# A change to a kernel

A Trainium2 kernel in raw Bass. Each change is traced through the code before it is run; then its result is given, and at the end why.

## The inputs

From the reference program:

~~~python
D_MODEL = 1024
BATCH = 1
SEQ = 1024
DEPTH = 1
GDN_HEADS = 8
GDN_HEAD_DIM = 128
GDN_WIDTH = GDN_HEADS * GDN_HEAD_DIM
GDN_CHUNK = 64
CONV_K = 5
DIL_GROUPS = ((128, 1), (512, 4), (2048, 16))
DIL_N_GROUPS = 3
DIL_HEADS_PER_GROUP = 4
DIL_HEADS = DIL_N_GROUPS * DIL_HEADS_PER_GROUP
DIL_HEAD_DIM = 128
DIL_WIDTH = DIL_HEADS * DIL_HEAD_DIM
DIL_OUT_WIDTH = DIL_HEADS_PER_GROUP * DIL_HEAD_DIM
DIL_BLOCK = 64
REL_BUCKETS = 32
REL_MAX_DIST = 1024
D_FF = 4 * D_MODEL
EPS = 1e-6
NEG = -1e30
C_QA = 0
C_KA = C_QA + GDN_WIDTH
C_VA = C_KA + GDN_WIDTH
C_ZA = C_VA + GDN_WIDTH
C_AF = C_ZA + GDN_WIDTH
C_AB = C_AF + GDN_HEADS
C_BF = C_AB + GDN_HEADS
C_BB = C_BF + GDN_HEADS
C_QB = C_BB + GDN_HEADS
C_KB = C_QB + DIL_WIDTH
C_VB = C_KB + DIL_WIDTH
C_GA = C_VB + DIL_WIDTH
C_GB = C_GA + D_MODEL
IN_COLS = C_GB + D_MODEL
CHUNK = 64
N_META = 16
D_MIX = D_MODEL
D_LRU = D_MIX // 2
D_ATT = D_MIX - D_LRU
N_ATT_HEADS = 4
ATT_VDIM = D_ATT // N_ATT_HEADS
N_LRU_BLOCKS = 8
def setup_inputs(seed=0):
    out = dict(first_inputs(seed))
    for name, value in second_inputs(seed + 1).items():
        if name != "x":
            out[name + "_2"] = value
    return out
def setup_inputs(seed=0):
    import zlib
    import numpy as np
    out = dict(_drawn_inputs(seed))
    spreads = {}
    factors = {}
    for name, (base, spread) in spreads.items():
        noise = np.random.default_rng([zlib.crc32(name.encode()), seed]).standard_normal(out[name].shape)
        drawn = base * np.exp(spread * noise) if base else spread * noise
        out[name] = __import__('jax').numpy.asarray(drawn.astype(out[name].dtype))
    for name, factor in factors.items():
        out[name] = (out[name] * factor).astype(out[name].dtype)
    return out
~~~

## The kernel

This version passes the check below. Parts that the changes do not touch are left out, as marked.

~~~python
from contextlib import ExitStack
import numpy as np
import concourse.bass as bass
from concourse import mybir
ALU = mybir.AluOpType
ACT = mybir.ActivationFunctionType
AX = mybir.AxisListType
F32 = mybir.dt.float32
F32R = mybir.dt.float32r
U8 = mybir.dt.uint8
P = 128
S = 1024
T = 1040
KT = 8
# ... lines 15 to 18 left out
SLOT = 2048
NAR = 52304
# ... lines 21 to 23 left out
    def __init__(self, nc, ctx, name, keys, step=1):
        self.sem = ctx.enter_context(nc.semaphore(name))
        self.name, self.step = name, step
        self.keys = list(keys)
        self.value = {k: step * (i + 1) for i, k in enumerate(self.keys)}
        self.n = 0
    def tick(self, key):
        assert self.n < len(self.keys) and self.keys[self.n] == key, (self.name, key, self.keys[self.n:self.n + 1])
        self.n += 1
        return self.sem, self.step
# ... lines 34 to 39 left out
    def tick(self):
        self.n += 1
        return self.sem, 1
# ... lines 43 to 46 left out
        self.do, self.seen = do, {}
    def wait_ge(self, flow, key):
        v = flow.at(key)
        if v > self.seen.get(flow.name, 0):
            self.seen[flow.name] = v
            self.do.wait_ge(flow.sem, v)
def merged(*threads):
    live = [[k, n, 0, a, b] for k, n, a, b in threads]
    order = []
    while live:
        t = min(live, key=lambda t: t[3] + (t[4] - t[3]) * (t[2] + 1) / t[1])
        order.append(t[0])
        t[2] += 1
        if t[2] == t[1]:
            live.remove(t)
    return order
def walk(order, make):
    live = {}
    for key in order:
        if key not in live:
            live[key] = make(key)
        next(live[key], None)
    for g in live.values():
        for _ in g:
            pass
def idle(n):
    for _ in range(n):
        yield
def bc(ap, *shape):
    return ap.to_broadcast(list(shape))
def view(v, shape):
    if len(shape) == 2:
        v = v.rearrange("p (a b) -> p a b", a=shape[0])
    if len(shape) == 3:
        v = v.rearrange("p (a b c) -> p a b c", a=shape[0], b=shape[1])
    return v
def program(nc, x, wst, wab, cwt, vecs, gate, relb, meta, lam, lruw, cst, onehot, rope, msk, out):
# ... lines 84 to 90 stand in the diff
                    if off:
                        c2.enter_context(nc.sbuf_tensor(f"b{off}_{n}", [P, off], F32))
                    wins[off, n] = c2.enter_context(nc.sbuf_tensor(f"r{off}_{n}", [P, n], F32R))
        ar = ctx.enter_context(nc.sbuf_tensor("ar", [P, NAR], F32))
        mk = ctx.enter_context(nc.sbuf_tensor("mk", [P, 7, 512], U8))
        ps = ctx.enter_context(nc.psum_tensor("ps", [P, 4096], F32))
        sc_g = nc.dram_tensor("sc_g", [16, 2, 512], F32, kind="Internal").ap()
        sc_o = nc.dram_tensor("sc_o", [8, P, 1024], F32, kind="Internal").ap()
# ... lines 99 to 102 left out
        def flow(name, keys, step=1):
            return Flow(nc, ctx, name, keys, step)
        def A(off, *shape):
            return view(ar[:, off:off + int(np.prod(shape))], shape)
        def R_(off, *shape):
            return view(wins[off, int(np.prod(shape))][:, :], shape)
        def bank(i, n=512):
            return ps[:, 512 * i:512 * i + n]
# ... lines 111 to 116 left out
        def stage_ends(en, name, k, left=False):
            if not left:
                stage_left(en, name, k)
            for other in ended:
# ... lines 121 to 129 stand in the diff
            sp.do.dma_start(place, wst[n]).then_inc(*f.tick(n))
        hT = A(0, KT, S)
        C0 = 16384
        ident, Um, Lm, MkF, MkB, ones = [A(C0 + 128 * i, 128) for i in range(6)]
        gates0 = C0 + 768
        gt = {n: A(gates0 + 128 * i, 8, 16) for i, n in enumerate(["g", "beta", "ngc", "gc", "egl", "dec", "negc", "egc"])}
        V0 = gates0 + 1024
# ... lines 137 to 140 left out
        R = 18432
# ... lines 142 to 270 left out
        ssq, ssk, sso, nk = [[A(o + 256 + 16 * j + 8 * i, 8) for i in range(2)] for j in range(4)]
# ... lines 272 to 316 left out
        fin_mm = flow("fin_mm", fins)
# ... lines 318 to 322 left out
        NPREP, NINV, NSCAN, NFIN = 16, 22, 3, 4
        plan = [merged((("prep", 0), 2 * NPREP, 0.0, 1.0), (("gates",), 14, 0.0, 0.9), (("bias",), 13, 0.3, 1.0))]
        for s in range(16):
            h, part = divmod(s, 2)
            threads = [(("inv", h, part), NINV, 0.0, 1.0)]
            if part == 1:
                threads.append((("scan", h, 0, 2), 2 * NSCAN, 0.5, 1.0))
            elif s >= 2:
                threads.append((("scan", h - 1, 2, 8), 6 * NSCAN, 0.0, 0.75))
            if part == 1 and s >= 3:
                threads.append((("fin", (s - 3) // 2), NFIN, 0.12, 0.48))
            if s < 14:
                threads.append((("prep%d" % part, h + 1), NPREP + 8 * (h + 1 in GATES), 0.0, 1.0))
# ... lines 336 to 342 stand in the diff
            return ap.rearrange("p (c n) -> p c n", c=4)
# ... lines 344 to 347 left out
        def q4(ap, j):
            return ap[:, 128 * j:128 * j + 128]
# ... lines 350 to 354 left out
        def mixed(base, b, j=None):
# ... lines 356 to 375 left out
        def pe_gates(t):
# ... lines 377 to 399 left out
        def pe_bank(t, f, key, projection=False):
# ... lines 401 to 503 left out
        def pe_scan(t, h, n0, n1):
# ... lines 505 to 541 left out
        def pe_fin(t, h):
# ... lines 543 to 545 left out
            for hf in range(2):
                bk = pe_bank5(t, fin_z, (h, hf))
                for j in range(4):
                    o = t.do.transpose(q4(bk, j), q4(oc[h % 2], 4 * hf + j), ident)
                o.then_inc(*fin_mm.tick((h, hf)))
                yield
        def pe_bias(t):
# ... lines 553 to 562 left out
        def pe_delta(t):
            def make(key):
# ... lines 565 to 571 stand in the diff
            tm, ga, be = gt["egc"], gt["g"], gt["beta"]
            pgv = bank(4)[:, 0:256].rearrange("p (c n) -> p c n", c=8)
# ... lines 574 to 578 left out
            a.do.activation(tm, tm, ACT.Exp, scale=-1.0).then_inc(*act_step.tick())
            a.do.activation(dtb[:, 16:32], dtb[:, 16:32], ACT.Exp).then_inc(*gate_a.tick("rate"))
            a.wait_ge(act_step, act_step.n)
            a.do.activation(tm, tm, ACT.Ln, bias=1.0).then_inc(*gate_a.tick("ln"))
            yield
            a.do.activation(be, pgv[:, :, 16:32], ACT.Exp, scale=-1.0).then_inc(*gate_a.tick("beta"))
# ... lines 585 to 588 left out
            a.do.activation(A(gates0 + 128 * 4, 128), pc[:, 128:256], ACT.Exp).then_inc(*gate_a.tick("egl"))
# ... lines 590 to 592 left out
            a.do.activation(gcT, bank(4)[:, 0:128], ACT.Copy).then_inc(*gate_a.tick("rows"))
            yield
        def act_part(a, h, s, hf, dst, scale=1.0):
            key = (h, s, hf)
            a.wait_ge(prep_mm, key)
            a.do.activation(dst[:, 512 * hf:512 * hf + 512], bank(place_of["prep_ev", key]), ACT.Copy, scale=scale).then_inc(*prep_ev.tick(key))
# ... lines 599 to 606 left out
        def act_squares(a, h, hf, s, ss, order):
            bk = bank(place_of["prep_ev", (h, s, hf)])
# ... lines 609 to 624 left out
        def act_fill(a, h):
# ... lines 626 to 630 left out
        def act_prep0(a, h):
# ... lines 632 to 715 left out
        def act_inv(a, h, part):
            k = lambda n: (h, part, n)
            before = hp[hp.index((h, part)) - 1] if (h, part) != (0, 0) else None
# ... lines 719 to 736 left out
            for n in LV:
# ... lines 738 to 740 left out
                if n < 6:
                    a.wait_ge(inv_mm, k(("XT", n)))
                    a.wait_ge(inv_dve, k(("XT", n - 1)))
                    a.do.activation(Xb, bank(3), ACT.Copy).then_inc(*inv_act.tick(k(("Xb", n))))
                    yield
                yield
        def act_scan(a, h, n0, n1):
            q = h % 2
            for n in range(n0, n1):
# ... lines 750 to 752 left out
                a.do.activation(WN, bank(6)[:, 0:256], ACT.Copy).then_inc(*scan_w.tick((h, n)))
                yield
                if n < 4:
                    a.wait_ge(scan_mm, (h, n, "o"))
                    if h >= 2:
                        a.wait_ge(fin_mm, (h - 2, 1))
# ... lines 759 to 762 left out
        def act_fin(a, h):
# ... lines 764 to 772 left out
        def act_bias(a):
            yield
            for n in range(12):
# ... lines 776 to 778 left out
                a.do.activation(trow[n % 2], bank(6 + n % 2)[:, 0:384], ACT.Copy).then_inc(*bias_row.tick(n))
                yield
        def act_delta(a):
            def make(key):
# ... lines 783 to 789 stand in the diff
            ga, tm, be = gt["g"], gt["egc"], gt["beta"]
# ... lines 791 to 818 left out
            v.do.tensor_tensor(A(gates0 + 128 * 5, 128), pc[:, 128:256], A(gates0 + 128 * 3, 128), ALU.subtract).then_inc(*gate_v.tick("dec"))
# ... lines 820 to 846 left out
        def dve_prep0(v, h):
# ... lines 848 to 850 left out
        def dve_prep1(v, h):
# ... lines 852 to 915 left out
        def dve_scan(v, h, n0, n1):
            q = h % 2
            B6, B7 = bank(6), bank(7)
            for n in range(n0, n1):
# ... lines 920 to 935 left out
                lo, hi = min(cc), max(cc)
# ... lines 937 to 948 left out
        def dve_fin(v, h):
# ... lines 950 to 955 left out
            for hf in range(2):
                v.wait_ge(fin_mm, (h, hf))
# ... lines 958 to 961 left out
        def dve_delta(v):
            def make(key):
                what, *of = key
                if what == "prep":
# ... lines 966 to 972 stand in the diff
            yield from idle(17 if h in GATES else 9)
# ... lines 974 to 978 left out
        def pool_inv(p, h, part):
            k = lambda n: (h, part, n)
            before = hp[hp.index((h, part)) - 1] if (h, part) != (0, 0) else None
            if before:
                p.wait_ge(inv_dve, (*before, "aq"))
# ... lines 984 to 992 left out
            if before:
                p.wait_ge(inv_mm, (*before, ("Y", 6)))
# ... lines 995 to 997 left out
        def pool_scan(p, h, n0, n1):
# ... lines 999 to 1015 left out
        def pool_fin(p, h):
# ... lines 1017 to 1023 left out
        def pool_delta(p):
# ... lines 1025 to 1028 left out
            o.then_inc(*filled.tick("raw"))
            def make(key):
# ... lines 1031 to 1037 stand in the diff
            yield from idle(13)
            sp.wait_ge(gate_a, "rows")
# ... lines 1040 to 1059 left out
        def sp_fill(sp, h):
            yield from sp_gate(sp, h, "g0")
            yield from sp_gate(sp, h, "g1")
        def sp_prep0(sp, h):
# ... lines 1064 to 1069 left out
        def sp_prep1(sp, h):
# ... lines 1071 to 1076 left out
        def sp_inv(sp, h, part):
# ... lines 1078 to 1082 left out
        def sp_fin(sp, h):
            yield from idle(3)
            sp.wait_ge(fin_z, (h, 1))
            sp.do.dma_start(sc_o[h], zt[h % 2]).then_inc(*o_saved[h % 2].tick(h))
            yield
        def sp_bias(sp):
# ... lines 1089 to 1093 left out
        def sp_delta(sp):
            sp.do.dma_start(oh, onehot).then_inc(*bias_in.tick("oh"))
            sp.do.dma_start(rb, relb).then_inc(*bias_in.tick("rb"))
            def make(key):
# ... lines 1098 to 1122 stand in the diff
                g, hh = divmod(n, 4)
                if g < 2:
                    src, dst = sc_t[n][127:127 + 128 * 383].rearrange("(a b) -> a b", b=383)[:, 0:256], bias[g][:, hh, :]
                else:
# ... lines 1127 to 1133 stand in the diff
            if g == 1:
                return [(r * 256 + a, n) for r in range(4) for a, n in ((0, 64), (64, 128), (192, 64))]
            return [(128 * i, 128) for i in range(8)]
        def tiles(g):
            if g == 2:
                return [(128 * i, 128 * i, 128, 0, [(i, 0, 128)]) for i in range(8)]
            L = S // DIL[g]
            res = []
            place_of = {a: (i, n) for i, (a, n) in enumerate(chunks(g))}
            for r in range(DIL[g]):
                for i in range(L // 128):
                    q0 = 128 * i
                    k0, k1 = max(q0 - 64, 0), min(q0 + 192, L)
                    parts, k = [], k0
                    while k < k1:
                        ci, n = place_of[r * L + k]
                        parts.append((ci, k - k0, n))
                        k += n
                    res.append((r * L + q0, r * L + k0, k1 - k0, k0 - (q0 - 64), parts))
            return res
# ... lines 1154 to 1162 stand in the diff
        ga_in = flow("ga_in", range(4), 16)
        tile_list = [(g, i) for g in range(3) for i in range(len(tiles(g)))]
        def tile_order(first, rest):
# ... lines 1166 to 1174 left out
        att_mm = flow("att_mm", tile_order(["s"], ["t", "u"]))
# ... lines 1176 to 1180 left out
        att_pv = flow("att_pv", [(g, i) for g, i in tile_list if len(tiles(g)[i][4]) == 2])
        att_o = flow("att_o", tile_list)
# ... lines 1183 to 1195 stand in the diff
                t.wait_ge(dil_ev, dil_keys[i - 2])
            else:
# ... lines 1198 to 1209 stand in the diff
                    yield
        def pe_qk(t, g):
            for c in range(2):
# ... lines 1213 to 1234 stand in the diff
                qo, ko, nk, bo, parts = todo[i]
                n = TN[g, i]
                SP = ps[:, 1024:2048].rearrange("p (h n) -> p h n", h=4)
                t.wait_ge(dil_ev, qk_keys(g)[-1])
# ... lines 1239 to 1245 stand in the diff
            for i in range(len(todo)):
                if i + 1 < len(todo):
                    logits(i + 1)
                yield
                qo, ko, nk, bo, parts = todo[i]
# ... lines 1251 to 1254 left out
                PT3 = PT[x_].rearrange("p (j n) -> p j n", j=8)
                t.wait_ge(att_exp, (g, i))
                if n:
                    before = tile_list[n - 1]
                    t.wait_ge(att_pa, before)
                    if before in att_pv.value:
                        t.wait_ge(att_pv, before)
# ... lines 1262 to 1264 left out
                o.then_inc(*att_mm.tick((g, i, "t")))
# ... lines 1266 to 1268 left out
                if len(parts) == 2:
                    t.wait_ge(att_pv, (g, i))
                t.wait_ge(dil_ev, v_keys(g)[-1])
                if n:
# ... lines 1273 to 1279 stand in the diff
            for key in gb_keys:
                yield from pe_cols(t, key, GB0 + key[1], key[2], key[3])
        def pe_dilated(t):
            for order in plan_dil:
# ... lines 1284 to 1290 stand in the diff
                            key = ("qk", g, c, sl, ct, hf)
                            yield from idle(2)
                            n = 512 // dil
                            dv = dstt[:, 2 * sl + ct, :].rearrange("p (r l) -> p l r", r=dil)[:, n * hf:n * hf + n, :]
                            sv = bank(dil_ev.keys.index(key) % 2).rearrange("p (l r) -> p l r", r=dil)
                            a.wait_ge(dil_mm, key)
                            if g == 0:
# ... lines 1298 to 1314 stand in the diff
                nk = todo[i][2]
                x_ = TN[g, i] % 2
                L3 = Lb[x_].rearrange("p (h n) -> p h n", h=4)[:, :, 0:nk]
                a.wait_ge(att_neg, (g, i))
                for hh in range(4):
                    o = a.do.activation(L3[:, hh, :], L3[:, hh, :], ACT.Exp, bias=nm[x_][:, hh:hh + 1], accum_out=Ob[x_][:, 516 + hh:517 + hh])
# ... lines 1321 to 1323 left out
            for i in range(len(todo)):
# ... lines 1325 to 1328 left out
                parts = todo[i][4]
# ... lines 1330 to 1332 left out
                PT3 = PT[x_].rearrange("p (j n) -> p j n", j=8)
                a.wait_ge(att_mm, (g, i, "t"))
                if wide(parts):
                    a.do.activation(PT3[:, 0:4, :], T3[:, 0:4, :], ACT.Copy).then_inc(*att_pa.tick((g, i)))
                else:
# ... lines 1338 to 1340 left out
                    a.do.activation(ov, iv_, ACT.Copy).then_inc(*att_pa.tick((g, i)))
                yield
                a.wait_ge(att_mm, (g, i, "u"))
                if n >= 2:
                    a.wait_ge(att_saved[x_], tile_list[n - 2])
                a.do.activation(Ob[x_][:, 0:512], bank(6), ACT.Copy).then_inc(*att_o.tick((g, i)))
                yield
        def act_gb(a, _):
            for i, key in enumerate(gb_keys):
                yield from idle(2)
                a.wait_ge(dil_mm, key)
                a.wait_ge(att_mm, (1, 7, "u"))
# ... lines 1353 to 1358 stand in the diff
        def dve_att(v, g):
            todo = tiles(g)
            def logits(i):
                qo, ko, nk, bo, parts = todo[i]
                n = TN[g, i]
                x_ = n % 2
                SP = ps[:, 1024:2048].rearrange("p (h n) -> p h n", h=4)
# ... lines 1366 to 1368 left out
                v.wait_ge(att_mm, (g, i, "s"))
                if n >= 2:
                    v.wait_ge(att_mm, (*tile_list[n - 2], "t"))
                v.do.tensor_tensor(L3, SP[:, :, 0:nk], bias[g][:, :, bo:bo + nk], ALU.add).then_inc(*att_sum.tick((g, i)))
# ... lines 1373 to 1377 left out
                v.do.tensor_scalar(nm[x_], O[:, 512:516], -1.0, None, ALU.mult).then_inc(*att_neg.tick((g, i)))
            logits(0)
            yield
            for i in range(len(todo)):
# ... lines 1382 to 1385 left out
                parts = todo[i][4]
                x_ = TN[g, i] % 2
                T3 = ps[:, 2048:3072].rearrange("p (j n) -> p j n", j=8)
                PT3 = PT[x_].rearrange("p (j n) -> p j n", j=8)
                if len(parts) == 2:
                    v.wait_ge(att_mm, (g, i, "t"))
                    if wide(parts):
                        v.do.tensor_copy(PT3[:, 4:8, :], T3[:, 4:8, :]).then_inc(*att_pv.tick((g, i)))
                    else:
                        m = parts[1][2]
                        ov = PT[x_].rearrange("p (h j n) -> p h j n", h=4, j=2)[0:m, :, 1, :]
                        iv_ = ps[0:m, 2048:3072].rearrange("p (h j n) -> p h j n", h=4, j=2)[:, :, 1, :]
                        v.wait_ge(att_pa, (g, i))
# ... lines 1399 to 1419 stand in the diff
            yield
            for i, (qo, *_) in enumerate(tiles(g)):
                yield from idle(3)
                x_ = TN[g, i] % 2
                r, l = divmod(qo, L)
                s0 = r + dil * l
                sp.wait_ge(att_o, (g, i))
                sp.wait_ge(att_exp, (g, i))
                sp.do.dma_start(sc_b[g][s0:s0 + dil * 127 + 1:dil, :], Ob[x_]).then_inc(*att_saved[x_].tick((g, i)))
                yield
        def sp_gb(sp, _):
            sp.wait_ge(gate_saved[0], gate_parts[-2])
            sp.wait_ge(gate_saved[1], gate_parts[-1])
# ... lines 1433 to 1454 stand in the diff
        cb_in = flow("cb_in", range(3), 16)
# ... lines 1456 to 1475 left out
        def pe_br(t, sec):
            src, nk = ((oT, 8), (obT, 4))[sec]
            for cb in range(4):
                n = (BA0, BB0)[sec] + cb
                place, f = w_slot(n)
                bv = view(place, (8, 256))
                for ct in range(2):
                    for hf in range(2):
                        k = (sec, cb, ct, hf)
                        hs = slice(512 * hf, 512 * hf + 512)
# ... lines 1486 to 1488 left out
                        if sec:
                            t.wait_ge(obT_set, 7)
# ... lines 1491 to 1496 stand in the diff
        def pe_cb(t):
# ... lines 1498 to 1511 left out
        def act_cb(a):
# ... lines 1513 to 1517 left out
            for i in range(8):
                yield
                a.wait_ge(cb_mm, i)
                a.do.activation(obT[:, :, 128 * i:128 * i + 128], bank(7).rearrange("p (j n) -> p j n", j=4), ACT.Copy).then_inc(*obT_set.tick(i))
# ... lines 1522 to 1525 left out
        def dve_cb(v):
# ... lines 1527 to 1533 left out
            for g in range(3):
                v.do.tensor_tensor(m[g], m[g], M4, ALU.subtract).then_inc(*cb_exp_in.tick(g))
# ... lines 1536 to 1563 left out
        def dve_br0(v):
            for k in br_keys[:16]:
                _, cb, ct, hf = k
# ... lines 1567 to 1571 left out
        def dve_branches(v):
            walk(plan_br, lambda key: dve_cb(v) if key[0] == "cb" else dve_br0(v))
            for k in br_keys[16:]:
                _, cb, ct, hf = k
# ... lines 1576 to 1587 left out
                sc = CBt[2][:, i, 512:516].rearrange("p (h n) -> p h n", n=1).to_broadcast([P, 4, 128])
                p.do.tensor_tensor(u, u, sc, ALU.mult).then_inc(*cb_u2.tick(i))
# ... lines 1590 to 1599 stand in the diff
                g_, f = gate_piece(k)
                if i >= 3:
# ... lines 1602 to 1622 left out
        h2 = (R_(0, 8, 1024), R_(39488, 8, 1024))
        WO0 = 50
        i8 = range(8)
        i8h = [(i, hf) for i in i8 for hf in range(2)]
        rows_mm = flow("rows_mm", [(i, cb) for i in i8 for cb in range(4)])
        rows_ev = flow("rows_ev", rows_mm.keys)
        row_in = flow("row_in", ["lnpost", "lnmlp", "meta", "lnmlppost", "nw2", "fnorm"], 16)
# ... lines 1630 to 1636 stand in the diff
                for hf in range(2):
                    if i:
                        t.wait_ge(turned_lo, ("h2", i - 1, hf))
                    for j in range(4):
                        kt = 4 * hf + j
                        o = t.do.transpose(q4(bank(4 + hf), j), JKn[:, 128 * kt:128 * kt + 128], ident)
                    o.then_inc(*turned.tick(("h2", i, hf)))
            for i in range(8):
                for cb in range(4):
                    place, f = w_slot(WO0 + cb)
                    wv = view(place, (8, 256))
# ... lines 1648 to 1661 left out
        def act_rows(a):
            def highs(i):
                for hf in range(2):
                    a.wait_ge(turned, ("h2", i, hf))
                    a.do.activation(h2[0][:, 4 * hf:4 * hf + 4, 128 * i:128 * i + 128], bank(4 + hf).rearrange("p (j n) -> p j n", j=4), ACT.Copy).then_inc(*turned_hi.tick(("h2", i, hf)))
            for i in range(8):
                y = YT[i % 2]
                for cb in range(4):
# ... lines 1670 to 1672 left out
                    a.do.activation(y[:, 256 * cb:256 * cb + 256], bank(cb, 256), ACT.Copy, scale=0.5).then_inc(*rows_ev.tick((i, cb)))
# ... lines 1674 to 1684 left out
        def dve_rows(v):
            def lows(i):
                sl = slice(128 * i, 128 * i + 128)
                for hf in range(2):
                    v.wait_ge(turned_hi, ("h2", i, hf))
                    v.do.tensor_tensor(h2[1][:, 4 * hf:4 * hf + 4, sl], bank(4 + hf).rearrange("p (j n) -> p j n", j=4), h2[0][:, 4 * hf:4 * hf + 4, sl].bitcast(F32), ALU.subtract).then_inc(*turned_lo.tick(("h2", i, hf)))
# ... lines 1691 to 1705 left out
                v.do.tensor_scalar(s1, s1, 1.0 / 1024, EPS, ALU.mult, ALU.add).then_inc(*norm_eps.tick(("h2", i)))
                v.wait_ge(row_in, "lnmlp")
                v.wait_ge(norm_pow, ("h2", i))
                v.do.scalar_tensor_tensor(out=JKn, in0=x1[:, i, :], scalar=s1, in1=mrow, op0=ALU.mult, op1=ALU.mult).then_inc(*norm_out.tick(("h2", i)))
# ... lines 1710 to 1715 left out
                p.do.tensor_tensor(st4[:, 8 + i:9 + i], st4[:, 8 + i:9 + i], mh_t, ALU.pow).then_inc(*norm_pow.tick(("h2", i)))
# ... lines 1717 to 1756 left out
        def mm3(t, o, l, r, first, last):
            t.do.matmul(o, l[0], r[0], start=first, stop=False)
            t.do.matmul(o, l[0], r[1], start=False, stop=False)
            return t.do.matmul(o, l[1], r[0], start=False, stop=last)
# ... lines 1761 to 1764 left out
        FT = [A(26624 + 512 * i, 512) for i in range(4)]
# ... lines 1766 to 1774 left out
        FFJ = {("ff1", 0): 0}
# ... lines 1776 to 1785 left out
        for (what, c), j in FFJ.items():
# ... lines 1787 to 1939 left out
                    v.do.tensor_tensor(fT[c % 2][1][:, ct, hs], ft, fT[c % 2][0][:, ct, hs].bitcast(F32), ALU.subtract).then_inc(*ff1_dve.tick(("lo", *k)))
# ... lines 1941 to 2065 left out
        PIECES = ((0, 16, 0), (16, 512, 0), (528, 512, 512))
# ... lines 2067 to 2076 left out
        PJV = 42
        for (what, ct), j in PJ.items():
            last_use[j] = pj_mm, (what, ct + 1, 2)
        for sl in range(2):
# ... lines 2081 to 2087 left out
        for key in plan_lru:
# ... lines 2089 to 2123 left out
        def pe_cols3(t, what, ct0, ns, after=None):
# ... lines 2125 to 2794 left out
def constants():
# ... lines 2796 to 2809 left out
    for g, dil in enumerate((1, 4, 8)):
# ... lines 2811 to 2818 left out
    inv = np.power(f(500000.0), -np.arange(0, 16, 2, dtype=f) / f(16)).astype(f)
# ... lines 2820 to 2829 left out
def stream(inp):
# ... lines 2831 to 2840 left out
    qb, kb, vb = 4128, 4128 + 1536, 4128 + 3072
    ga = vb + 1536
    gates = [ga + 256 * j for j in range(8)]
    for h in range(8):
        if 1 <= h <= 4:
            s.append(cols(w_in, gates[h - 1]))
        s.append(cols(w_in, 128 * h, 1024 + 128 * h))
# ... lines 2848 to 2855 stand in the diff
        s.append(cols(w_in, gates[j]))
    for j in range(4):
        s.append(cols(inp["w_branch_a"][0], 256 * j))
    for j in range(4):
        s.append(cols(inp["w_branch_b"][0], 256 * j))
# ... lines 2861 to 2874 left out
def kernel(**inputs):
# ... lines 2876 to 2880 left out
    def put(name, a):
        a = np.ascontiguousarray(a)
        arrays[name] = a
        return nc.dram_tensor(name, a.shape, mybir.dt.from_np(a.dtype), kind="ExternalInput").ap()
# ... lines 2885 to 2911 left out
~~~

## The check

Each version is built for the chip and then run in the instruction-level simulator with its race detector on. The run must end, and the outputs must be finite and agree with the reference within bounds. A version can fail by a data race, a semaphore race, a deadlock, NaN or inf, wrong values, a read of memory that it has not written, or a refusal by the build. The simulator fills memory that was never written with NaN and refuses most reads of bytes that still belong to an earlier tile.

## Change 1, to the kernel above

~~~diff
--- before.py
+++ after.py
@@ -84,7 +84,7 @@
     with ExitStack() as ctx:
         wins = {}
         for off, n in ([(0, 8192), (39488, 8192), (51776, 128), (51904, 128)] + [(1024 * i, 1024) for i in range(8)]
-                       + [(39488 + 1024 * i, 1024) for i in range(8)] + [(SLOT * i, SLOT) for i in (6, 7, 13, 14, 15, 16, 17, 18)]
+                       + [(39488 + 1024 * i, 1024) for i in range(8)] + [(SLOT * i, SLOT) for i in (4, 5, 6, 7, 13, 14, 15, 16, 17, 18)]
                        + [(30720 + SLOT * i, SLOT) for i in range(4)] + [(39488 + SLOT * i, SLOT) for i in range(4)] + [(8192, 1024), (9216, 1024)] + [(47680, SLOT), (49728, SLOT)]):
             if (off, n) not in wins:
                 with ExitStack() as c2:
@@ -121,9 +121,12 @@
                 if other != name:
                     en.wait_ge(ended[other], k)
         NW, W2 = 102, 54
+        NS, QK0, VW0, GB0 = 26, (22, 30, 36), (26, 28, 34), 40
         w_loaded = [flow(f"w_loaded{i}", [n for n in range(NW) if (n % 4 if n < W2 else n % 2) == i], 16) for i in range(4)]
         def w_slot(n):
             i = n % 4 if n < W2 else n % 2
+            if NS <= n < GB0 + 2:
+                return A(8192 + 2 * SLOT * (1 - n % 2), SLOT), w_loaded[i]
             return A(49728 if n == W2 else 8192 + SLOT * i, SLOT), w_loaded[i]
         def w_load(sp, n):
             place, f = w_slot(n)
@@ -336,7 +339,7 @@
             else:
                 threads.append((("fill", 8 + part), 16, 0.0, 1.0))
             plan.append(merged(*threads))
-        plan.append(merged((("scan", 7, 2, 8), 6 * NSCAN, 0.0, 0.3), (("fin", 7), NFIN, 0.32, 0.5), (("qk", 0), 33, 0.0, 1.0)))
+        plan.append(merged((("scan", 7, 2, 8), 6 * NSCAN, 0.0, 0.3), (("fin", 7), NFIN, 0.32, 0.5), (("qk", 0), 33, 0.0, 1.0), (("split",), 5, 0.6, 0.97)))
         def col(n, c, d, h):
             return gt[n][:, POS[c], d * 8 + h:d * 8 + h + 1]
         def four(ap):
@@ -565,7 +568,7 @@
                 what, *of = key
                 if what == "prep":
                     return both(pe_prep0(t, 0), pe_prep1(t, 0))
-                return {"gates": pe_gates, "prep0": pe_prep0, "prep1": pe_prep1, "inv": pe_inv, "scan": pe_scan, "fin": pe_fin, "bias": pe_bias, "qk": pe_qk, "fill": pe_fill}[what](t, *of)
+                return {"gates": pe_gates, "prep0": pe_prep0, "prep1": pe_prep1, "inv": pe_inv, "scan": pe_scan, "fin": pe_fin, "bias": pe_bias, "qk": pe_qk, "fill": pe_fill, "split": lambda t: idle(1)}[what](t, *of)
             for order in plan:
                 walk(order, make)
         def act_gates(a):
@@ -783,7 +786,7 @@
                 what, *of = key
                 if what == "prep":
                     return both(act_prep0(a, 0), act_prep1(a, 0))
-                return {"gates": act_gates, "prep0": act_prep0, "prep1": act_prep1, "inv": act_inv, "scan": act_scan, "fin": act_fin, "bias": act_bias, "qk": act_qk, "fill": act_fill}[what](a, *of)
+                return {"gates": act_gates, "prep0": act_prep0, "prep1": act_prep1, "inv": act_inv, "scan": act_scan, "fin": act_fin, "bias": act_bias, "qk": act_qk, "fill": act_fill, "split": act_h_split}[what](a, *of)
             for order in plan:
                 walk(order, make)
         def dve_gates(v):
@@ -966,7 +969,7 @@
                     return both(dve_prep0(v, 0), dve_prep1(v, 0))
                 if what in ("bias", "qk", "fill"):
                     return idle(1)
-                return {"gates": dve_gates, "prep0": dve_prep0, "prep1": dve_prep1, "inv": dve_inv, "scan": dve_scan, "fin": dve_fin}[what](v, *of)
+                return {"gates": dve_gates, "prep0": dve_prep0, "prep1": dve_prep1, "inv": dve_inv, "scan": dve_scan, "fin": dve_fin, "split": dve_h_split}[what](v, *of)
             for order in plan:
                 walk(order, make)
         def pool_prep1(p, h):
@@ -1031,7 +1034,7 @@
                 what, *of = key
                 if what == "prep":
                     return both(idle(NPREP), pool_prep1(p, 0))
-                return idle(1) if what in ("gates", "prep0", "bias", "qk", "fill") else {"prep1": pool_prep1, "inv": pool_inv, "scan": pool_scan, "fin": pool_fin}[what](p, *of)
+                return idle(1) if what in ("gates", "prep0", "bias", "qk", "fill", "split") else {"prep1": pool_prep1, "inv": pool_inv, "scan": pool_scan, "fin": pool_fin}[what](p, *of)
             for order in plan:
                 walk(order, make)
         def sp_gates(sp):
@@ -1098,25 +1101,28 @@
                 what, *of = key
                 if what == "prep":
                     return both(sp_prep0(sp, 0), sp_prep1(sp, 0))
-                return idle(1) if what == "scan" else {"gates": sp_gates, "prep0": sp_prep0, "prep1": sp_prep1, "inv": sp_inv, "fin": sp_fin, "bias": sp_bias, "qk": sp_qk, "fill": sp_fill}[what](sp, *of)
+                return idle(1) if what in ("scan", "split") else {"gates": sp_gates, "prep0": sp_prep0, "prep1": sp_prep1, "inv": sp_inv, "fin": sp_fin, "bias": sp_bias, "qk": sp_qk, "fill": sp_fill}[what](sp, *of)
             for order in plan:
                 walk(order, make)
         o = R
-        qp = [A(o + 8192 * i, 4, 1024) for i in range(2)]
-        kp = [A(o + 8192 * i + 4096, 4, 1024) for i in range(2)]
-        o += 16384
-        Vt = A(o, 12, 512)
-        o += 6144
-        bias = [A(o, 4, 256), A(o + 1024, 4, 256), A(o + 2048, 4, 128)]
-        o += 2560
+        qp, kp = A(o, 4, 1024), A(o + 4096, 4, 1024)
+        o += 8192
+        Vt = [A(o, 9, 512), A(o + 4608, 12, 512), A(o, 8, 512)]
+        VT1 = o + 4608
+        o += 10752
         Lb = [A(o + 1024 * i, 1024) for i in range(2)]
         o += 2048
+        nm = [A(o + 4 * i, 4) for i in range(2)]
+        o += 64
+        assert o == 39488
+        o += 8192
         PT = [A(o + 1024 * i, 1024) for i in range(2)]
         o += 2048
         Ob = [A(o + 520 * i, 520) for i in range(2)]
         o += 1040
-        nm = [A(o + 4 * i, 4) for i in range(2)]
-        assert o + 8 <= NAR
+        BIAS1 = o
+        bias = [A(gates0, 4, 256), A(BIAS1, 4, 256), A(BIAS1 + 1024, 4, 128)]
+        assert BIAS1 + 1536 <= NAR
         bias_set = flow("bias_set", range(12), 16)
         def sp_skew(sp):
             for n in range(12):
@@ -1127,7 +1133,6 @@
                     src, dst = sc_t[n][191:191 + 128 * 383].rearrange("(a b) -> a b", b=383)[:, 0:128], bias[2][:, hh, :]
                 sp.do.dma_start(dst, src).then_inc(*bias_set.tick(n))
         DIL = (1, 4, 8)
-        QK0, VW0, GB0 = 22, 26, 40
         def chunks(g):
             if g == 0:
                 return [(0, 64)] + [(64 + 128 * i, 128) for i in range(7)] + [(960, 64)]
@@ -1154,9 +1159,9 @@
         def wide(parts):
             return len(parts) == 2 and all(n == 128 for _, _, n in parts)
         qk_keys = lambda g: [("qk", g, c, sl, ct, hf) for c in range(2) for sl in range(2) for ct in range(2) for hf in range(2)]
-        v_keys = lambda g: [("v", g, i) for i in range(len(chunks(g)))]
+        v_keys = lambda g: [("v", g, sl, i) for sl in range(2) for i in range(len(chunks(g)))]
         gb_keys = [("gb", c, ct, hf) for c in range(2) for ct in range(2) for hf in range(2)]
-        dil_keys = qk_keys(0) + v_keys(0) + qk_keys(1) + v_keys(1) + qk_keys(2) + v_keys(2) + gb_keys
+        dil_keys = qk_keys(0) + v_keys(0) + v_keys(1) + qk_keys(1) + v_keys(2) + qk_keys(2) + gb_keys
         dil_mm = flow("dil_mm", dil_keys)
         dil_ev = flow("dil_ev", dil_keys)
         gb_saved = [flow(f"gb_saved{q}", gb_keys[q::4], 16) for q in range(4)]
@@ -1183,13 +1188,56 @@
         att_saved = [flow(f"att_saved{x_}", [k for n, k in enumerate(tile_list) if n % 2 == x_], 16) for x_ in range(2)]
         TN = {k: n for n, k in enumerate(tile_list)}
         steps_att = lambda g: 4 * len(tiles(g)) + 2
-        plan_dil = [[("v", 0)] * 10,
-                    merged((("att", 0), 34, 0.0, 1.0), (("qk", 1), 33, 0.0, 1.0)), [("v", 1)] * 13,
-                    merged((("att", 1), 34, 0.0, 1.0), (("qk", 2), 33, 0.0, 1.0)), [("v", 2)] * 9,
+        plan_dil = [[("v", 0)] * 19,
+                    merged((("att", 0), 34, 0.0, 1.0), (("v", 1), 25, 0.0, 1.0)), [("qk", 1)] * 33,
+                    merged((("att", 1), 34, 0.0, 1.0), (("v", 2), 17, 0.0, 1.0)), [("qk", 2)] * 33,
                     merged((("att", 2), 34, 0.0, 1.0), (("gb", 3), 17, 0.0, 1.0))]
-        gbst = [A(R + 20480 + 512 * i, 512) for i in range(4)]
-        mT, oT = A(R, 8, 1024), A(R + 8192, 8, 1024)
-        oa_in = flow("oa_in", [0], 16)
+        gbst = [A(gates0 + 512 * i, 512) for i in range(2)] + [A(BIAS1 + 512 * i, 512) for i in range(2)]
+        mT, oT = A(R, 8, 1024), A(VT1, 8, 1024)
+        oa_in = flow("oa_in", range(3), 16)
+        hT_part = [R_(1024 * kt, 1024) for kt in range(8)], [R_(39488 + SLOT * (kt // 2), SLOT)[:, 1024 * (kt % 2):1024 * (kt % 2) + 1024] for kt in range(8)]
+        def act_h_split(a):
+            for r in range(4):
+                a.wait_ge(fin_mm, (7, 1))
+                if r >= 2:
+                    a.wait_ge(turned_lo, ("rest", r - 2))
+                a.do.activation(R_(34816 + SLOT * (r % 2), SLOT), A(SLOT * r, SLOT), ACT.Copy).then_inc(*turned_hi.tick(("rest", r)))
+                yield
+            act_w_split(a, NS)
+            yield
+        def dve_h_split(v):
+            for r in range(4):
+                v.wait_ge(fin_mm, (7, 1))
+                v.wait_ge(turned_hi, ("rest", r))
+                v.do.tensor_tensor(R_(39488 + SLOT * r, SLOT), A(SLOT * r, SLOT), R_(34816 + SLOT * (r % 2), SLOT).bitcast(F32), ALU.subtract).then_inc(*turned_lo.tick(("rest", r)))
+                yield
+            dve_w_split(v, NS)
+            yield
+        def act_h_round(a):
+            a.wait_ge(dil_mm, qk_keys(0)[-1])
+            for kt in range(0, 8, 2):
+                a.wait_ge(turned_lo, ("rest", kt // 2))
+                a.do.activation(hT_part[0][kt], hT[:, kt, :], ACT.Copy).then_inc(*turned_hi.tick(("round", kt)))
+        def dve_h_round(v):
+            v.wait_ge(dil_mm, qk_keys(0)[-1])
+            for kt in range(1, 8, 2):
+                v.wait_ge(turned_lo, ("rest", kt // 2))
+                v.do.tensor_copy(hT_part[0][kt], hT[:, kt, :]).then_inc(*turned_lo.tick(("round", kt)))
+        def split_keys(odd):
+            return [("rest", r) for r in range(4)] + [("w", NS)] + [("round", kt) for kt in range(odd, 8, 2)] + [("w", n) for n in range(NS + 1, GB0 + 2)]
+        def w_pair(n):
+            o = 8192 + 2 * SLOT * (1 - n % 2)
+            return R_(o + SLOT, SLOT), R_(o, SLOT)
+        def act_w_split(a, n):
+            place, f = w_slot(n)
+            a.wait_ge(f, n)
+            if n < NS + 2:
+                a.wait_ge(dil_mm, ("qk", 0, n - NS, 1, 1, 1))
+            a.do.activation(w_pair(n)[0], place, ACT.Copy).then_inc(*turned_hi.tick(("w", n)))
+        def dve_w_split(v, n):
+            hi, lo = w_pair(n)
+            v.wait_ge(turned_hi, ("w", n))
+            v.do.tensor_tensor(lo, w_slot(n)[0], hi.bitcast(F32), ALU.subtract).then_inc(*turned_lo.tick(("w", n)))
         def dil_bank(t, key):
             i = dil_mm.keys.index(key)
             if i >= 2:
@@ -1198,12 +1246,20 @@
                 t.wait_ge(prep_ev, halves[-1])
             return bank(i % 2)
         def pe_cols(t, key, n, ct, hf):
-            place, f = w_slot(n)
-            wv = view(place, (8, 256))
-            t.wait_ge(f, n)
+            cs, hs = slice(128 * ct, 128 * ct + 128), slice(512 * hf, 512 * hf + 512)
+            if n < NS:
+                place, f = w_slot(n)
+                wv = view(place, (8, 256))
+                t.wait_ge(f, n)
+            else:
+                wv = [view(w_, (8, 256)) for w_ in w_pair(n)]
+                t.wait_ge(turned_lo, ("w", n))
             bk = dil_bank(t, key)
             for kt in range(8):
-                o = t.do.matmul(bk, wv[:, kt, 128 * ct:128 * ct + 128], hT[:, kt, 512 * hf:512 * hf + 512], start=(kt == 0), stop=(kt == 7))
+                if n < NS:
+                    o = t.do.matmul(bk, wv[:, kt, cs], hT[:, kt, hs], start=(kt == 0), stop=(kt == 7))
+                else:
+                    o = mm3(t, bk, [w_[:, kt, cs] for w_ in wv], [h_[kt][:, hs] for h_ in hT_part], kt == 0, kt == 7)
                 if kt == 7:
                     o.then_inc(*dil_mm.tick(key))
                 if kt % 4 == 3:
@@ -1213,22 +1269,23 @@
                 for sl in range(2):
                     for ct in range(2):
                         for hf in range(2):
-                            yield from pe_cols(t, ("qk", g, c, sl, ct, hf), QK0 + 6 * g + 2 * c + sl, ct, hf)
+                            yield from pe_cols(t, ("qk", g, c, sl, ct, hf), QK0[g] + 2 * c + sl, ct, hf)
         def pe_v(t, g):
             dil = DIL[g]
             L = S // dil
-            for i, (a, n) in enumerate(chunks(g)):
-                bk = dil_bank(t, ("v", g, i))
-                for sl in range(2):
-                    place, f = w_slot(VW0 + 6 * g + sl)
-                    wv = view(place, (8, 256))
-                    t.wait_ge(f, VW0 + 6 * g + sl)
+            for sl in range(2):
+                n = VW0[g] + sl
+                wv = [view(w_, (8, 256)) for w_ in w_pair(n)]
+                t.wait_ge(turned_lo, ("w", n))
+                for i, (a, m) in enumerate(chunks(g)):
+                    bk = dil_bank(t, ("v", g, sl, i))
+                    r, l = divmod(a, L)
                     for kt in range(8):
-                        r, l = divmod(a, L)
-                        lh = hT[:, kt, r + dil * l:r + dil * l + dil * (n - 1) + 1:dil]
-                        o = t.do.matmul(bk[0:n, 256 * sl:256 * sl + 256], lh, wv[:, kt, :], start=(kt == 0), stop=(kt == 7))
-                o.then_inc(*dil_mm.tick(("v", g, i)))
-                yield
+                        t.wait_ge(turned_lo if kt % 2 else turned_hi, ("round", kt))
+                        lh = [h_[kt][:, r + dil * l:r + dil * l + dil * (m - 1) + 1:dil] for h_ in hT_part]
+                        o = mm3(t, bk[0:m, 0:256], lh, [w_[:, kt, :] for w_ in wv], kt == 0, kt == 7)
+                    o.then_inc(*dil_mm.tick(("v", g, sl, i)))
+                    yield
         def pe_att(t, g):
             todo = tiles(g)
             def logits(i):
@@ -1239,7 +1296,7 @@
                 if n:
                     t.wait_ge(att_sum, tile_list[n - 1])
                 for hh in range(4):
-                    o = t.do.matmul(SP[:, hh, 0:nk], qp[g % 2][:, hh, qo:qo + 128], kp[g % 2][:, hh, ko:ko + nk], start=True, stop=True)
+                    o = t.do.matmul(SP[:, hh, 0:nk], qp[:, hh, qo:qo + 128], kp[:, hh, ko:ko + nk], start=True, stop=True)
                 o.then_inc(*att_mm.tick((g, i, "s")))
             logits(0)
             yield
@@ -1273,7 +1330,7 @@
                     t.wait_ge(att_o, tile_list[n - 1])
                 for hh in range(4):
                     for j, (ci, c0, m) in enumerate(parts):
-                        o = t.do.matmul(q4(bank(6), hh), PT3[0:m, 2 * hh + j, :], Vt[0:m, ci, 128 * hh:128 * hh + 128], start=(j == 0), stop=(j == len(parts) - 1))
+                        o = t.do.matmul(q4(bank(6), hh), PT3[0:m, 2 * hh + j, :], Vt[g][0:m, ci, 128 * hh:128 * hh + 128], start=(j == 0), stop=(j == len(parts) - 1))
                 o.then_inc(*att_mm.tick((g, i, "u")))
                 yield
         def pe_gb(t, _):
@@ -1284,7 +1341,7 @@
                 walk(order, lambda key: {"qk": pe_qk, "v": pe_v, "att": pe_att, "gb": pe_gb}[key[0]](t, key[1]))
         def act_qk(a, g):
             dil = DIL[g]
-            for c, (dstt, scale) in enumerate(((qp[g % 2], 128.0 ** -0.5), (kp[g % 2], 1.0))):
+            for c, (dstt, scale) in enumerate(((qp, 128.0 ** -0.5), (kp, 1.0))):
                 for sl in range(2):
                     for ct in range(2):
                         for hf in range(2):
@@ -1298,17 +1355,24 @@
                                 a.wait_ge(z_out, 7)
                                 a.wait_ge(scan_mm, (6, 7, "o"))
                                 a.wait_ge(scan_kd, (6, 7))
-                            if g == 2:
-                                a.wait_ge(att_mm, (0, 7, "u"))
+                            if g:
+                                a.wait_ge(att_mm, (g - 1, 7, "s"))
                             a.do.activation(dv, sv, ACT.Copy, scale=scale).then_inc(*dil_ev.tick(key))
+                            if g and (ct, hf) == (0, 1):
+                                act_w_split(a, QK0[g] + 2 * c + sl + 1)
         def act_v(a, g):
-            for i, (_, n) in enumerate(chunks(g)):
-                key = ("v", g, i)
-                yield
-                a.wait_ge(dil_mm, key)
-                if g:
-                    a.wait_ge(att_mm, (g - 1, 7, "u"))
-                a.do.activation(Vt[0:n, i, :], bank(dil_ev.keys.index(key) % 2)[0:n, :], ACT.Copy).then_inc(*dil_ev.tick(key))
+            if g == 0:
+                act_h_round(a)
+            for sl in range(2):
+                for i, (_, n) in enumerate(chunks(g)):
+                    key = ("v", g, sl, i)
+                    yield
+                    a.wait_ge(dil_mm, key)
+                    if g == 2:
+                        a.wait_ge(att_mm, (0, 7, "u"))
+                    a.do.activation(Vt[g][0:n, i, 256 * sl:256 * sl + 256], bank(dil_ev.keys.index(key) % 2)[0:n, 0:256], ACT.Copy).then_inc(*dil_ev.tick(key))
+                    if i == 4:
+                        act_w_split(a, VW0[g] + sl + 1)
         def act_att(a, g):
             todo = tiles(g)
             def logits(i):
@@ -1353,6 +1417,8 @@
                 if i >= 4:
                     a.wait_ge(gb_saved[i % 4], gb_keys[i - 4])
                 a.do.activation(gbst[i % 4], bank(dil_ev.keys.index(key) % 2), ACT.Tanh, scale=0.5).then_inc(*dil_ev.tick(key))
+                if i == 1:
+                    act_w_split(a, GB0 + 1)
         def act_dilated(a):
             for order in plan_dil:
                 walk(order, lambda key: {"qk": act_qk, "v": act_v, "att": act_att, "gb": act_gb}[key[0]](a, key[1]))
@@ -1399,21 +1465,39 @@
                         v.do.tensor_copy(ov, iv_).then_inc(*att_pv.tick((g, i)))
                 yield
                 yield
+        def dve_qk(v, g):
+            for n in range(4):
+                yield from idle(4)
+                dve_w_split(v, QK0[g] + n + 1)
+                yield from idle(4)
+        def dve_v(v, g):
+            if g == 0:
+                dve_h_round(v)
+            for sl in range(2):
+                yield from idle(5)
+                dve_w_split(v, VW0[g] + sl + 1)
+                yield from idle(len(chunks(g)) - 5)
+        def dve_gb(v, _):
+            yield from idle(4)
+            dve_w_split(v, GB0 + 1)
         def dve_dilated(v):
             for order in plan_dil:
-                walk(order, lambda key: {"qk": lambda *_: idle(1), "v": lambda *_: idle(1), "att": dve_att, "gb": lambda *_: idle(1)}[key[0]](v, key[1]))
+                walk(order, lambda key: {"qk": dve_qk, "v": dve_v, "att": dve_att, "gb": dve_gb}[key[0]](v, key[1]))
         def sp_qk(sp, g):
             for c in range(2):
                 for sl in range(2):
                     yield from idle(8)
                     sp.wait_ge(dil_mm, ("qk", g, c, sl, 1, 1))
-                    w_load(sp, QK0 + 6 * g + 2 * c + sl + 4)
+                    if g:
+                        w_load(sp, QK0[g] + 2 * c + sl + 2)
+                    elif sl == 0:
+                        w_load(sp, NS + c)
         def sp_v(sp, g):
             n = len(chunks(g))
-            yield from idle(n)
-            sp.wait_ge(dil_mm, ("v", g, n - 1))
             for sl in range(2):
-                w_load(sp, VW0 + 6 * g + sl + 4)
+                yield from idle(n)
+                sp.wait_ge(dil_mm, ("v", g, sl, n - 1))
+                w_load(sp, VW0[g] + sl + 2)
         def sp_att(sp, g):
             dil = DIL[g]
             L = S // dil
@@ -1433,22 +1517,27 @@
             sp.wait_ge(att_mm, (1, 7, "u"))
             sp.wait_ge(o_saved[0], 6)
             sp.wait_ge(o_saved[1], 7)
-            sp.do.dma_start(oT, sc_o.rearrange("a p n -> p a n")).then_inc(*oa_in.tick(0))
+            sp.do.dma_start(oT[:, 0:6, :], sc_o[0:6].rearrange("a p n -> p a n")).then_inc(*oa_in.tick(0))
             for i, key in enumerate(gb_keys):
                 yield from idle(2)
                 _, c, ct, hf = key
                 sp.wait_ge(dil_ev, key)
                 sp.do.dma_start(sc_h[12 + 2 * c + ct][:, 512 * hf:512 * hf + 512], gbst[i % 4]).then_inc(*gb_saved[i % 4].tick(key))
                 if i % 4 == 3:
-                    w_load(sp, GB0 + c + 4)
+                    for n in range(2):
+                        w_load(sp, GB0 + 2 + 2 * c + n)
         def sp_dilated(sp):
             for order in plan_dil:
                 walk(order, lambda key: {"qk": sp_qk, "v": sp_v, "att": sp_att, "gb": sp_gb}[key[0]](sp, key[1]))
+            for kt in (6, 7):
+                sp.wait_ge(att_mm, (2, kt, "t"))
+                sp.wait_ge(oa_in, kt - 6)
+                sp.do.dma_start(oT[:, kt, :], sc_o[kt]).then_inc(*oa_in.tick(kt - 5))
             sp.wait_ge(att_mm, (2, 7, "s"))
             for cb in range(4):
                 sp.do.dma_start(mT[:, 2 * cb:2 * cb + 2, :], sc_h[2 * cb:2 * cb + 2].rearrange("a p n -> p a n")).then_inc(*ga_in.tick(cb))
-        obT = A(R + 16384, 4, 1024)
-        CB0 = R + 20480
+        obT = A(R + 8192, 4, 1024)
+        CB0 = VT1 + 8192
         CBt = [A(CB0 + 4160 * i, 8, 520) for i in range(3)]
         gtmp = [A(C0 + 128 + 512 * i, 512) for i in range(3)]
         M4, D4 = A(CB0 + 12480, 8, 4), A(CB0 + 12512, 8, 4)
@@ -1491,6 +1580,8 @@
                         else:
                             t.wait_ge(oa_in, 0)
                         for kt in range(nk):
+                            if not sec and kt >= 6:
+                                t.wait_ge(oa_in, kt - 5)
                             o = t.do.matmul(br_bank(k), bv[:, kt, 128 * ct:128 * ct + 128], src[:, kt, hs], start=(kt == 0), stop=(kt == nk - 1))
                         o.then_inc(*br_mm.tick(k))
                         yield
@@ -1590,10 +1681,10 @@
         def sp_branches(sp):
             sp.wait_ge(att_saved[0], tile_list[22])
             sp.wait_ge(att_saved[1], tile_list[23])
+            for q in range(4):
+                sp.wait_ge(gb_saved[q], gb_keys[4 + q])
             for g in range(3):
                 sp.do.dma_start(CBt[g], sc_b[g].rearrange("(i p) n -> p i n", p=P)).then_inc(*cb_in.tick(g))
-            for q in range(4):
-                sp.wait_ge(gb_saved[q], gb_keys[4 + q])
             def gate_load(i):
                 k = br_keys[16 + i]
                 _, cb, ct, hf = k
@@ -1630,7 +1721,8 @@
         x_set = flow("x_set", [(n, i) for n in (1, 2) for i in i8])
         x_saved = flow("x_saved", [(n, i) for n in (1, 2) for i in i8], 16)
         norm_out = flow("norm_out", [("h2", i) for i in i8] + [("m", 0)] + [("u", i) for i in i8])
-        turned, turned_hi, turned_lo = [flow(n, [("h2", i, hf) for i, hf in i8h] + [("m", 0, hf) for hf in range(2)] + [("u", i, hf) for i, hf in i8h]) for n in ("turned", "turned_hi", "turned_lo")]
+        turned, turned_hi, turned_lo = [flow(n, before + [("h2", i, hf) for i, hf in i8h] + [("m", 0, hf) for hf in range(2)] + [("u", i, hf) for i, hf in i8h])
+                                        for n, before in (("turned", []), ("turned_hi", split_keys(0)), ("turned_lo", split_keys(1)))]
         def pe_rows(t):
             def turn(i):
                 t.wait_ge(norm_out, ("h2", i))
@@ -2848,8 +2940,8 @@
         s.append(cols(w_in, 2048 + 128 * h, 3072 + 128 * h))
     for j in (4, 5):
         s.append(cols(w_in, gates[j]))
-    for g in range(3):
-        for base in (qb, kb, vb):
+    for g, bases in ((0, (qb, kb, vb)), (1, (vb, qb, kb)), (2, (vb, qb, kb))):
+        for base in bases:
             for j in range(2):
                 s.append(cols(w_in, base + 512 * g + 256 * j))
     for j in (6, 7):
~~~

### Trace

1. Hunks in order.
- Windows: adds SLOT*4 and SLOT*5 (8192, 10240).
- `w_slot`: pieces 26..41 load raw to 12288 (even) or 8192 (odd).
- Plan: a `split` thread of 5 steps, dispatched to ACT and DVE.
- Arena: single qp/kp, three Vt views, Lb, nm, an 8192-word gap at 39488, PT, Ob, BIAS1; bias[0] at gates0.
- `v_keys` gains sl; `dil_keys` and `plan_dil` are reordered; gbst, oT, oa_in change.
- New h and w splits, roundings, mm3 products; sp loads re-indexed.
- obT and CB0 move; gb_saved waits precede the CBt loads; turned flows are prefixed; the stream is reordered.

2. Space. R=18432: qp to 22528, kp to 26624. Vt[0] is 26624..31232, Vt[1] 31232..37376, Vt[2] 26624..30720. Lb ends at 39424, nm at 39488, so the assert holds. The gap ends at 47680, PT at 49728, Ob at 50768, and BIAS1+1536 = 52304 = NAR. Both asserts hold exactly.

3. Windows. `w_pair` uses 8192, 10240, 12288, 14336, all now listed. Scratch 34816 and 36864 are SLOT*17 and 18. hT lo uses 39488+2048r and hT hi uses 1024*kt, all listed. No missing key.

4. Stream and indices. Group 0 uses 22..25 for q,k and 26,27 for v. Group 1 uses v 28,29 and q,k 30..33; group 2 uses v 34,35 and q,k 36..39; gates are 40,41. This matches `QK0, VW0, GB0 = (22, 30, 36), (26, 28, 34), 40`.

5. Can a piece overwrite a live one? Old slots put 22,23 at 12288,14336 and 24,25 at 8192,10240. Load 26 (raw 12288) follows `("qk", 0, 0, 0, 1, 1)`, so 22 is finished. Its hi at 14336 covers 23, and `a.wait_ge(dil_mm, ("qk", 0, n - NS, 1, 1, 1))` waits for 23's last product. For 27 the same wait with c=1 covers 25. From 28 on, load n follows the last product of n-2, so raw and hi are both free; the split waits for the load. DVE writes lo over raw after `turned_hi`, when ACT has read it. PE waits `turned_lo`. Closed.

6. Key order on turned flows. ACT: rest 0..3, w26, round 0,2,4,6, then v0 gives 27,28; v1 29,30; qk1 31..34; v2 35,36; qk2 37..40; gb 41. DVE runs the same with odd rounds. This equals `split_keys`, so no tick assertion fires. turned_hi stays ACT's alone and turned_lo DVE's alone; `value` includes the prefix for later waits.

7. Do the walks wait on each other in a circle? In v1 (12 chunks), ACT evicts chunk 4 at step 5 and splits 29; DVE's `idle(5)` puts its half at step 5 too, and the second at step 17 on both. In qk, ACT's split falls at steps 4, 12, 20, 28, and so does DVE's. In gb both are at step 4. Load 29 is issued at the end of sp_v 0; load 40 follows qk2 key 11, ACT needs it at key 13. Counts 19, 25, 17 are 18, 24, 16 plus one. The split thread runs at 0.6..0.97, after fin's 0.32..0.5, and piece 26 needs only c=0 products. No cycle appears.

8. In-place hT rounding. ACT rounds even kt after `dil_mm` of the last qk 0 key and `turned_lo` rest kt//2, so PE's fp32 reads and DVE's subtraction are over. DVE rounds odd kt after its own subtraction, which followed ACT's copy. PE waits the right flow per kt. Scratch 34816 is reused at r>=2 only after turned_lo r-2. Vt[1] and Lb later cover the scratch, after rest 3 was consumed.

9. qp/kp reuse: `a.wait_ge(att_mm, (g - 1, 7, "s"))` precedes overwriting; there are 8 tiles per group, so 7 is last. Vt[2] over Vt[0] waits `(0, 7, "u")`. PE waits the last v key and last qk key of its group.

10. oT at 31232: columns 0..5 cover Vt[1] exactly, loaded after `(1, 7, "u")`. Column 6 is Lb[0], column 7 Lb[1]; tiles 22 and 23 are their last users, and the loads wait for "t". oa_in ticks 0,1,2 are serialised by the waits; PE waits kt-5 for kt 6 and 7.

11. gbst 0,1 lie over bias[0], gbst 2,3 over bias[1]; ACT waits `(1, 7, "u")`. CBt spans 39424..51904, over hT lo, PT, Ob and gbst; the moved gb_saved waits cover gb products and buffers, and att_saved covers Ob, PT and nm. obT over Vt[2] follows data loaded after all tiles. gtmp shares 17152..18048 with gbst; the printed gate_load is defined after the gb_saved waits, although its destination line is left out.

12. Does the split overwrite live GDN bytes? It waits only `fin_mm (7, 1)`; zt[1] may still be written and saved to sc_o[7]. The addresses of oc and zt are left out. The former Vt, bias, Lb and PT occupied 34816..47616 with no printed o_saved wait, which suggests zt is outside. New PT, Ob and BIAS1 reach 48664..52304, which the former dilated layout did not use; its earlier tenants are unseen. bias[0] over the gates is written by sp_skew after SP has waited the last qk 0 product, which PE issues behind fin 7, so the scans are done.

13. Engines. ACT and DVE write SBUF from SBUF, legal; mm3 has f32r on both sides; outputs of 256 or 512 fp32 fit one bank. The hi+lo split keeps three products, so precision should stay close to fp32.

14. Weighing: the printed orderings close. The riskiest new access is the split into 34816..47680 while head 7 finishes, guarded by `v.wait_ge(fin_mm, (7, 1))` and ACT's counterpart. The remaining risk is a race with an unseen tenant there or above 48664. The forecast is a pass.

Verdict before the run: it passes the check (chance of passing: 66 in 100).

### Result

The version passed the check. It also gave the right result on a Trainium2 chip.

## Why change 1 passed

A near version read memory that it had not written, or went out of bounds:

~~~text
RuntimeError: Attempt to read data for sbuf tensor r0_8192 (id: 6) accessed memory that's potentially conflicting with
  - r0_1024 (line 93, 
~~~

From that version to this one:

~~~diff
--- before.py
+++ after.py
@@ -1196,4 +1196,5 @@
         mT, oT = A(R, 8, 1024), A(VT1, 8, 1024)
         oa_in = flow("oa_in", range(3), 16)
+        hT_part = [R_(1024 * kt, 1024) for kt in range(8)], [R_(39488 + SLOT * (kt // 2), SLOT)[:, 1024 * (kt % 2):1024 * (kt % 2) + 1024] for kt in range(8)]
         def act_h_split(a):
             for r in range(4):
@@ -1217,10 +1218,10 @@
             for kt in range(0, 8, 2):
                 a.wait_ge(turned_lo, ("rest", kt // 2))
-                a.do.activation(R_(1024 * kt, 1024), A(1024 * kt, 1024), ACT.Copy).then_inc(*turned_hi.tick(("round", kt)))
+                a.do.activation(hT_part[0][kt], hT[:, kt, :], ACT.Copy).then_inc(*turned_hi.tick(("round", kt)))
         def dve_h_round(v):
             v.wait_ge(dil_mm, qk_keys(0)[-1])
             for kt in range(1, 8, 2):
                 v.wait_ge(turned_lo, ("rest", kt // 2))
-                v.do.tensor_copy(R_(1024 * kt, 1024), A(1024 * kt, 1024)).then_inc(*turned_lo.tick(("round", kt)))
+                v.do.tensor_copy(hT_part[0][kt], hT[:, kt, :]).then_inc(*turned_lo.tick(("round", kt)))
         def split_keys(odd):
             return [("rest", r) for r in range(4)] + [("w", NS)] + [("round", kt) for kt in range(odd, 8, 2)] + [("w", n) for n in range(NS + 1, GB0 + 2)]
@@ -1259,5 +1260,5 @@
                     o = t.do.matmul(bk, wv[:, kt, cs], hT[:, kt, hs], start=(kt == 0), stop=(kt == 7))
                 else:
-                    o = mm3(t, bk, [w_[:, kt, cs] for w_ in wv], [h_[:, kt, hs] for h_ in h2], kt == 0, kt == 7)
+                    o = mm3(t, bk, [w_[:, kt, cs] for w_ in wv], [h_[kt][:, hs] for h_ in hT_part], kt == 0, kt == 7)
                 if kt == 7:
                     o.then_inc(*dil_mm.tick(key))
@@ -1282,5 +1283,5 @@
                     for kt in range(8):
                         t.wait_ge(turned_lo if kt % 2 else turned_hi, ("round", kt))
-                        lh = [h_[:, kt, r + dil * l:r + dil * l + dil * (m - 1) + 1:dil] for h_ in h2]
+                        lh = [h_[kt][:, r + dil * l:r + dil * l + dil * (m - 1) + 1:dil] for h_ in hT_part]
                         o = mm3(t, bk[0:m, 0:256], lh, [w_[:, kt, :] for w_ in wv], kt == 0, kt == 7)
                     o.then_inc(*dil_mm.tick(("v", g, sl, i)))
~~~

The easiest place to break was the hi half of hT, whose bytes have several names. ACT and DVE round hT in place into eight windows, `hT_part[0][kt]`, which are `R_(1024 * kt, 1024)`. DVE writes the lo half through `R_(39488 + SLOT * r, SLOT)`.

The arena also holds `h2 = (R_(0, 8, 1024), R_(39488, 8, 1024))`, windows over the same addresses. The near version let PE read `h_[:, kt, hs] for h_ in h2`. Its message says the read of `r0_8192` met bytes conflicting with `r0_1024`: the window of 8192 words was read while the last writer of the first 1024 was another window. The operand is likely the first product of `pe_v`, since `("v", 0)` is the first split work on PE. The message carries the rule: in the simulator, bytes must in most reads be read under the tensor that last wrote them.

The `hT_part = ...` line keeps this right. Its first list is the tensors the rounding writes. Its second is the `SLOT` windows `dve_h_split` writes, sliced to 1024. `pe_cols` and `pe_v` now read both halves through it. Order is held by the waits on `turned_hi` or `turned_lo` for `("round", kt)`. Addresses match in both versions, so the near fault looks like the checker's alone; on a chip it was not run.

The trace in hindsight. The forecast was right. Step 8 closed the order of the rounding, and step 3 listed the windows `1024*kt` and `39488+2048r`. But step 3 asked only whether the keys exist ("No missing key"), and no step asked under which tensor name PE reads the bytes, which is where the near version failed. The pass was therefore reached without closing that risk.

Step 12 rests on the left-out addresses of oc and zt, unseen tenants above 48664, and the unprinted place where `sp_skew` is called. Step 11 leaves open the destination line of gate_load. The passing run shows that the race detector found no fault in these places in that run, and the chip gave the right result.

To carry over. When several tensors are laid over the same bytes, check for each new operand that it is read through the tensor that last wrote those bytes, besides checking that the window exists and the semaphores order the accesses.
